# A change to a kernel

A Trainium2 kernel in raw Bass. Each change is traced through the code before it is run; then its result is given, and at the end why.

## The inputs

From the reference program:

~~~python
D_MODEL = 1024
BATCH = 1
SEQ = 256
DEPTH = 2
GRID_W = 64
CTX_LEN = 256
EPS = 1e-6
MIX_WIDTH = D_MODEL
FOURIER_WIDTH = MIX_WIDTH // 4
N_FOURIER_HEADS = 4
FOURIER_HEAD_DIM = FOURIER_WIDTH // N_FOURIER_HEADS
POOL_WIDTH = MIX_WIDTH // 4
POOL_WINDOWS = (2, 4, 8, 16)
POOL_GROUP_DIM = POOL_WIDTH // len(POOL_WINDOWS)
ATTN_WIDTH = MIX_WIDTH // 2
HEAD_DIM = 128
N_Q_HEADS = ATTN_WIDTH // HEAD_DIM
N_KV_HEADS = 2
Q_PER_KV = N_Q_HEADS // N_KV_HEADS
KV_WIDTH = N_KV_HEADS * HEAD_DIM
ROPE_HALF = HEAD_DIM // 2
ROPE_THETA = 10000.0
Q_BLOCK = 128
F_OFF = 0
P_OFF = F_OFF + FOURIER_WIDTH
Q_OFF = P_OFF + POOL_WIDTH
K_OFF = Q_OFF + ATTN_WIDTH
V_OFF = K_OFF + KV_WIDTH
IN_WIDTH = V_OFF + KV_WIDTH
N_EXPERTS = 16
EC_CAPACITY_FACTOR = 2
EXPERT_FF = D_MODEL
CHUNK = 64
D_RWKV = D_MODEL // 2
RWKV_HEAD = 64
RWKV_HEADS = D_RWKV // RWKV_HEAD
LORA_W = 64
LORA_A = 64
LORA_V = 32
LORA_G = 160
RWKV_GN_EPS = 64e-5
D_MLSTM = D_MODEL // 2
MLSTM_HEADS = 4
CONV_W = 4
def setup_inputs(seed=0):
    out = dict(first_inputs(seed))
    for name, value in second_inputs(seed + 1).items():
        if name != "x":
            out[name + "_2"] = value
    return out
def setup_inputs(seed=0):
    import zlib
    import numpy as np
    out = dict(_drawn_inputs(seed))
    spreads = {}
    factors = {'norm1_g': 6.621,
     'norm2_g': 4.078,
     'q_norm_g': 8.0,
     'k_norm_g': 8.0,
     'rw_w_up_2': 3.898,
     'rw_a0_2': 3.094,
     'rw_k_k_2': 197.382,
     'rw_gn_w_2': 58.832,
     'rw_gn_b_2': 129.879,
     'vres_bias_2': 200.0,
     'ml_conv_b_2': 8.0,
     'ml_i_bias_2': 200.0,
     'ml_norm_w_2': 52.93,
     'ffn1_norm_2': 8.0,
     'rw_k_a_2': 3.926,
     'rw_r_k_2': 4.021,
     'vres_down_2': 8.0,
     'vres_up_2': 8.0,
     'ffn2_norm_2': 8.0}
    for name, (base, spread) in spreads.items():
        noise = np.random.default_rng([zlib.crc32(name.encode()), seed]).standard_normal(out[name].shape)
        drawn = base * np.exp(spread * noise) if base else spread * noise
        out[name] = __import__('jax').numpy.asarray(drawn.astype(out[name].dtype))
    for name, factor in factors.items():
        out[name] = (out[name] * factor).astype(out[name].dtype)
    return out
~~~

## The kernel

This version passes the check below. Parts that the changes do not touch are left out, as marked.

~~~python
from contextlib import ExitStack
import numpy as np
import concourse.bass as bass
from concourse import mybir
F32 = mybir.dt.float32
ALU = mybir.AluOpType
ACT = mybir.ActivationFunctionType
AX = mybir.AxisListType
P = 128
D = 1024
KC = D // P
SEQ = 256
TT = SEQ // P
DEPTH = 2
NE = 16
# ... lines 16 to 18 left out
HD = 128
NQ = 4
# ... lines 21 to 27 stand in the diff
TILE = KC * 512
D_FF = 2816
FC = D_FF // P
CH = 64
ZC = 48
# ... lines 33 to 36 left out
    def at(self, n):
        return self.base + n
class Steps:
# ... lines 40 to 44 left out
    def settle(self):
        if self.order.count > 0:
            self.eng.wait_ge(self.order.h, self.order.count)
# ... lines 48 to 50 left out
class Core:
    def __init__(self, nc, ctx):
        self.nc = nc
        self.signals = []
        def sig(name):
# ... lines 56 to 62 stand in the diff
        self.pe = sig("matmuls_ready")
        self.pe2 = sig("down_products_ready")
# ... lines 65 to 79 left out
        self.first = sig("conditioning_landed")
# ... lines 81 to 103 left out
        self.headed = sig("head_products")
        self.opened = sig("output_gate_ready")
# ... lines 106 to 116 left out
        self.chosen = sig("chosen_tokens_ready")
        self.shared = sig("token_shares_ready")
        self.gathered = sig("tokens_gathered")
        self.staged = sig("expert_inputs_ready")
        self.given = sig("shares_turned_and_read")
        self.scattered = sig("expert_outputs_scattered")
# ... lines 123 to 128 stand in the diff
        for s in self.signals:
            s.base = s.count
    def mark(self, ins, s):
        ins.then_inc(s.h, 1)
        s.count += 1
    def load(self, eng, loads, signal=None):
        signal = self.loaded if signal is None else signal
        for place, src in loads:
            eng.dma_start(place, src).then_inc(signal.h, 16)
            signal.count += 16
    def all_loaded(self, eng):
        eng.wait_ge(self.loaded.h, self.loaded.count)
    def place_tiles(self, allowed, opened, shut):
        free, self.home, self.turn, self.due = list(range(SLOTS)) + opened[0], [], [], {}
# ... lines 143 to 149 stand in the diff
                here = [s for s in free if s in allowed(n)]
                if not here:
                    break
                free.remove(here[0])
                loads[here[0]] += 1
                self.home.append(here[0])
                self.turn.append(loads[here[0]])
                self.due.setdefault(used, []).append(n)
    def slot(self, n):
# ... lines 159 to 165 stand in the diff
    def refill(self, sp, n0, count):
        for n in range(n0, n0 + count):
            if n + 1 in self.due:
                sp.wait_ge(self.used.h, n + 1)
                self.follow(sp, n)
    def arrived(self, pe, n):
        pe.wait_ge(self.landed[self.home[n]].h, 16 * self.turn[n])
# ... lines 173 to 179 left out
class Norm:
    def __init__(self, K, X, H, sq, gain, source, eps=EPS):
        self.K, self.X, self.H, self.sq, self.gain, self.source, self.eps = K, X, H, sq, gain, source, eps
        self.sum, self.var, self.r = K.tmp[:, 0:SEQ], K.tmp[:, SEQ:2 * SEQ], K.tmp[:, 2 * SEQ:3 * SEQ]
    def refresh(self, v, c):
        K, x = self.K, self.X[:, c, :]
# ... lines 186 to 191 left out
        K = self.K
# ... lines 193 to 208 left out
        K = self.K
# ... lines 210 to 213 left out
        K, sq = self.K, self.sq
# ... lines 215 to 220 left out
        K = self.K
# ... lines 222 to 224 left out
        K = self.K
# ... lines 226 to 228 left out
    def scalar_root(self, a_):
        K = self.K
        a_.wait_ge(K.turned.h, K.turned.at(1))
# ... lines 232 to 256 stand in the diff
    a_.wait_ge(K.dve.h, K.dve.at(2))
    K.mark(a_.activation(K.tmp[:, 512:512 + n], K.tmp[:, 512:512 + n], ACT.Sqrt), K.act)
def unit_tensor(K, pe, n, bank):
# ... lines 260 to 272 left out
def ada_product(K, pe, sil, n, bank):
    w = K.slot(n).rearrange("p (k f) -> p k f", k=KC)
    for k in range(KC):
        q = 32 * (k % 4)
        m = pe.matmul(K.PS[q:q + 32, bank, :], sil[:, k, :], w[:, k, :], start=k < 4, stop=k >= 4,
                      skip_group_check=True, tile_position=(0, q))
# ... lines 279 to 286 left out
def opening_stage(K, sil, cT, R, H, rows, bias, ada, gain, ga, first):
    nc, n0, N = K.nc, K.eaten, 4
    one = 1 if first else 0
    with nc.Block() as block:
        @block.sync
        def _(sp):
            K.refill(sp, n0, N)
        @block.scalar
        def _(a_):
            if first:
                a_.wait_ge(K.first.h, K.first.count)
                a_.wait_ge(K.dve2.h, K.dve2.at(1))
                K.mark(a_.activation(sil[:, :, 0:2], cT, ACT.Silu), K.act2)
                a_.wait_ge(K.tokens.h, K.tokens.count)
            unit_scalar_head(K, a_, R, H)
            for t in range(N):
                if t == 2:
                    unit_scalar_root(K, a_, 512)
                a_.wait_ge(K.used.h, n0 + t + 1)
                K.mark(a_.activation(rows[:, t * 512:(t + 1) * 512], K.PS[:, t % 2, :], ACT.Copy), K.act2)
# ... lines 307 to 323 left out
        def _(v):
            st = Steps(v, K.dve_order)
            if first:
                K.mark(v.memset(sil, 0.0), K.dve2)
                v.wait_ge(K.tokens.h, K.tokens.count)
            unit_vector(K, v, st, R, H, 512, 7)
            v.wait_ge(K.pe.h, K.pe.at(2))
            st(v.tensor_tensor(ada[:, 0:16, :], columns_of(K, 2, 0, 32), bc(bias[:, 0:16], 2, 2), ALU.add))
            st(v.tensor_scalar(ga, ada[:, 8:16, :], 1.0, None, ALU.add))
            st(v.tensor_tensor(ga, ga, bc(gain, 2, 2), ALU.mult))
    K.eaten += N
    K.end()
def heads_project_stage(K, H, n, ga, shift, sil, groups, loads, zero):
    nc, n0, tiles = K.nc, K.eaten, len(groups)
    jobs = [job for group in groups for job in group]
    with nc.Block() as block:
        @block.sync
        def _(sp):
            K.refill(sp, n0, tiles)
# ... lines 343 to 347 left out
        def made(eng, c):
            t, last, count = place_of[c]
            if last:
                eng.wait_ge(K.used.h, n0 + t + 1)
            else:
                eng.wait_ge(K.pe.h, K.pe.at(count))
# ... lines 354 to 389 left out
        def _(a_):
            for k in range(KC):
                K.mark(a_.activation(H[:, k, SEQ:2 * SEQ], H[:, k, SEQ:2 * SEQ], ACT.Identity, scale=ga[:, k, 1:2],
                                     bias=shift[:, k, 1:2]), K.odd)
            a_.wait_ge(K.dve2.h, K.dve2.at(1))
            K.load(a_, loads)
# ... lines 396 to 414 left out
def head_norm_rope_stage(K, x, sizes, gains, sq, turned, stat):
# ... lines 416 to 419 left out
    with K.nc.Block() as block:
        @block.scalar
        def _(a_):
            for h in range(half, heads):
                K.mark(a_.activation(sq[:, h, 0:sizes[h]], x[:, h, 0:sizes[h]], ACT.Square), K.act2)
            a_.wait_ge(K.dve.h, K.dve.at(2 * half + heads - half + 1))
            K.mark(a_.activation(stat[:, 0:nc_], stat[:, 32:32 + nc_], ACT.Sqrt), K.act)
        @block.tensor
        def _(pe):
            for i, (h, t) in enumerate(cols):
# ... lines 430 to 434 left out
                m = pe.matmul(K.PS[:, 0, i:i + 1], sq[:, h, t * P:(t + 1) * P], K.ones[:, 0:1], start=i == 0, stop=i == nc_ - 1,
                              skip_group_check=True)
# ... lines 437 to 473 left out
def attention_stage(K, q, k, v_, jobs, prob, probT, stat, mix, sil=None, rows=None, NA=0, sums=()):
    nc, n0 = K.nc, K.eaten
# ... lines 476 to 483 left out
    with nc.Block() as block:
# ... lines 485 to 522 left out
        def _(sp):
            K.refill(sp, n0, NA)
# ... lines 525 to 529 left out
        def _(v):
# ... lines 531 to 537 left out
            for i in range(n):
# ... lines 539 to 542 left out
                if i < NA:
                    v.wait_ge(K.used.h, n0 + i + 1)
# ... lines 545 to 622 left out
        def _(v):
            st = Steps(v, K.dve_order)
            v.wait_ge(K.pe.h, K.pe.at(1))
            K.mark(v.tensor_copy(G, K.PS[:, 0:2, :]), K.dve)
            v.wait_ge(K.pe.h, K.pe.at(2))
            K.mark(v.tensor_copy(Dp, K.PS[:, 2:4, 0:SEQ]), K.dve)
            v.wait_ge(K.pe.h, K.pe.at(3))
            K.mark(v.tensor_copy(Y, K.PS[:, 4:6, 0:SEQ]), K.dve)
            v.wait_ge(K.pe.h, K.pe.at(4))
            for c in range(2):
                st.go(v.tensor_scalar(mix[:, 2 + c, t0:t0 + SEQ], K.PS[:, 6, c * 256:(c + 1) * 256],
                                      W["pool_scale"][:, c:c + 1], None, ALU.mult))
            v.wait_ge(K.pe.h, K.pe.at(5))
            st(v.tensor_copy(mix[:, 0:2, t0:t0 + SEQ], K.PS[:, 7, :].rearrange("p (c t) -> p c t", c=2)))
    K.end()
def gather(pe, M, S, g, piece, bank):
    s, half = piece // 2, piece % 2
    for c in range(4):
        for t in range(TT):
            m = pe.matmul(bank[:, c * P:(c + 1) * P], M.Htm[:, s * TT + t, (4 * half + c) * P:(4 * half + c + 1) * P],
                          M.selr[g % 2][:, (t * S + s) * P:(t * S + s + 1) * P], start=c + t == 0, stop=c == 3 and t == TT - 1,
                          skip_group_check=True)
# ... lines 645 to 650 left out
def choose(K, st, v, M, S, g, codes):
    n, pick, chosen = S * TT, M.Pg[g % 2], M.selr[g % 2]
# ... lines 653 to 657 left out
    v.wait_ge(K.chosen.h, K.chosen.count)
# ... lines 659 to 662 left out
def mix_route_stage(K, mix, R, streams, ada, norm2, bias, sil, rows, wr, wr2, M):
    nc, n0, S = K.nc, K.eaten, streams
    n, nt = S * SEQ, S * TT
    shift, scale, gate2 = ada[:, 24:32, :], ada[:, 32:40, :], ada[:, 40:48, :]
    ga = K.ga2
# ... lines 668 to 672 left out
    work, place, code = (K.tmp[0:S * NE, 256 * j:256 * j + 256] for j in (1, 2, 3))
# ... lines 674 to 678 left out
    with nc.Block() as block:
        @block.sync
        def _(sp):
            K.refill(sp, n0, 4)
        @block.tensor
        def _(pe):
# ... lines 685 to 697 left out
            for c in range(KC):
# ... lines 699 to 707 left out
                if c == 0:
                    for k in range(KC):
                        m = pe.matmul(PR[0:2, 400:400 + NE], shift[:, k, :], wr[:, k, :], start=k == 0, stop=k == KC - 1,
                                      skip_group_check=True)
# ... lines 712 to 724 left out
            for i in range(TT):
                m = pe.matmul(PR[0:S * NE, i * P:(i + 1) * P], aff[:, i * S * NE:(i + 1) * S * NE], K.ident, start=i == 0, stop=i == TT - 1,
                              skip_group_check=True)
# ... lines 728 to 736 left out
            pe.wait_ge(K.chosen.h, K.chosen.at(1))
# ... lines 738 to 740 left out
        def _(a_):
# ... lines 742 to 760 left out
            for t in range(2):
                a_.wait_ge(K.used.h, n0 + 2 + t + 1)
# ... lines 763 to 769 left out
        def _(v):
# ... lines 771 to 777 left out
            for c in range(KC):
                if c % 4 < 3:
                    v.wait_ge(K.pe.h, K.pe.at(3 * (c // 4) + c % 4 + 1))
                else:
                    v.wait_ge(K.used.h, n0 + c // 4 + 1)
# ... lines 783 to 793 left out
            v.wait_ge(K.first.h, K.first.at(1))
# ... lines 795 to 801 left out
            v.wait_ge(K.first.h, K.first.at(2))
# ... lines 803 to 822 left out
            for piece in range(1, 2 * S, 2):
                v.wait_ge(K.pe2.h, K.pe2.at(piece + 1))
                for out, src, c, s in expert_columns(M, 0, piece, K.PS[:, piece, :]):
                    st.go(v.tensor_scalar(out, src, ga[:, c, s:s + 1], shift[:, c, s:s + 1], ALU.mult, ALU.add))
            st.settle()
# ... lines 828 to 834 stand in the diff
    def first(e):
        return n0 + (4 + 6 * (e - 1) if e else 0)
    def down(e):
        return n0 + 6 * NE - 2 if e == NE - 1 else first(e + 1) + 4
# ... lines 839 to 850 left out
        return [(g, p, 6 + p % 2) for p in range(a, b)]
# ... lines 852 to 858 stand in the diff
                n = first(e) + 2 * hf
                K.arrived(pe, n)
                K.arrived(pe, n + 1)
                w = [K.slot(n + j).rearrange("p (k f) -> p k f", k=KC) for j in range(2)]
# ... lines 863 to 877 left out
            def down_up(e):
# ... lines 879 to 882 left out
                if e >= 1:
# ... lines 884 to 889 stand in the diff
                        if k == KC - 1:
                            K.mark(m, K.used)
            added = 0
            for e in range(NE + 1):
# ... lines 894 to 905 left out
                for g, piece, i in gathers(e):
                    if g >= 2:
                        pe.wait_ge(K.chosen.h, K.chosen.at(g - 1))
# ... lines 909 to 911 left out
                for g, bank in turns(e):
                    if g >= 2:
                        pe.wait_ge(K.shared.h, K.shared.at(g - 1))
# ... lines 915 to 938 left out
        def _(a_):
# ... lines 940 to 943 left out
            def act_hidden(e):
                for hf in range(2):
                    a_.wait_ge(K.used.h, first(e) + 2 * hf + 2)
                    K.mark(a_.activation(hs[64:64 + S * CAP, hf, :], K.PS[0:S * CAP, hf, :], ACT.Silu), K.act)
            def act_out(e):
                a_.wait_ge(K.used.h, down(e) + 2)
# ... lines 950 to 965 left out
        def _(v):
# ... lines 967 to 971 left out
            def vector_out(e):
                v.wait_ge(K.used.h, down(e) + 2)
# ... lines 974 to 977 left out
            for e in range(NE + 1):
# ... lines 979 to 995 left out
                if e in (2, 6):
                    g = e // 4 + 2
                    if g == 3:
                        v.wait_ge(K.gathered.h, K.gathered.at(2 * S))
# ... lines 1000 to 1005 stand in the diff
    at, out = 0, {}
    for name, width in items:
        out[name] = (at, width)
        at += width
    return out, at
CONST1, N_CONST1 = columns([("ident", P), ("ones", P), ("rotT", P), ("pick", 2), ("dft_d", 256), ("cos", SEQ), ("sin", SEQ),
                            ("iota", CAP)])
# ... lines 1013 to 1019 stand in the diff
    ada, ga1, ga2 = K.small[:, 0:96].rearrange("p (j s) -> p j s", s=2), \
        K.small[:, 96:112].rearrange("p (j s) -> p j s", s=2), K.small[:, 112:128].rearrange("p (j s) -> p j s", s=2)
    sil = K.sil.rearrange("p (k s) -> p k s", k=KC)
    K.ga2 = ga2
    for layer in range(layers):
        last = layer == DEPTH - 1
        n_out = SEQ if last else 2 * SEQ
        streams = n_out // SEQ
        vec = K.vec[:, layer * N_VEC1:(layer + 1) * N_VEC1]
# ... lines 1029 to 1037 left out
        scr = A[:, 10240:12288]
        W = {"dft_n": A[:, 12288:13312].rearrange("p (i s t) -> p i s t", i=2, s=2),
# ... lines 1040 to 1043 left out
        loads = [(W["dft_n"], T["dft_n"]), (W["pool_m"], T["pool_m"]),
# ... lines 1045 to 1071 left out
        M = Arrays()
        M.Htm, M.hs, M.hT = A[:, 0:4096].rearrange("p (i f) -> p i f", i=4), A[:, 4096:5120].rearrange("p (h f) -> p h f", h=2), \
            A[:, 5120:5632].rearrange("p (k s) -> p k s", k=KC)
        M.Pg, M.selr, M.GT = (A[:, 5632:6144], A[:, 11264:11776]), (A[:, 11776:12288], A[:, 16384:16896]), (A[:, 10240:10752], A[:, 10752:11264])
        M.XS = [A[:, 12288 + 2048 * b:14336 + 2048 * b].rearrange("p (k e s) -> p k e s", k=KC, e=4) for b in range(2)]
        M.Y = [K.H[:, 2048 * b:2048 * b + 2048].rearrange("p (s f) -> p s f", s=2) for b in range(2)]
# ... lines 1078 to 1084 stand in the diff
NH = 8
NM = 4
NCH = SEQ // CH
# ... lines 1088 to 1094 stand in the diff
    up = scr[:, 2048:2560].rearrange("p (c t) -> p c t", c=2)
    BODY = 3
    LOOPS = (STEPS - 2) // BODY
    MEAN = 6
    with nc.Block() as block:
# ... lines 1100 to 1123 left out
        def add(pe, j, b, n, wait, first=False, last=False):
            wait(n)
            w = K.slot(n).rearrange("p (c f) -> p c f", c=4)[:, 0:2, :]
            for c in range(2):
                pe.wait_ge(K.dve.h, K.dve.at(0) + 2 * j + c + 1)
                for o in range(KC):
                    m = pe.matmul(K.PS[:, o // 2, (o % 2) * SEQ:(o % 2 + 1) * SEQ], w[:, c, o * P:(o + 1) * P], hid[:, b, c, :],
                                  start=first and c == 0 and o % 2 == 0, stop=last and c == 1 and o % 2 == 1,
                                  skip_group_check=True)
            m.then_inc(K.pe2.h, 1)
        @block.tensor
        def _(pe):
# ... lines 1136 to 1140 left out
            with pe.Fori(0, LOOPS) as i:
                def looped(n):
                    pe.wait_ge(K.landed[K.home[n]].h, 16 * i + 16 * K.turn[n])
# ... lines 1144 to 1149 left out
            pe.sem_inc(K.used.h, 2 * STEPS)
        @block.sync
        def _(sp):
            def hidden_used(j):
# ... lines 1154 to 1159 stand in the diff
            K.follow(sp, n0 + 1)
            add_used(0)
            K.follow(sp, n0 + 2)
            win, wout = K.ffn_src
            with sp.Fori(0, LOOPS - 1) as i:
                for b in range(BODY):
                    hidden_used(BODY * i + b + 2)
                    sp.dma_start(K.slot(n0 + 3 + 2 * b), win[bass.ds(BODY * i + b + 5, 1), :, :]
                                 .rearrange("o p f -> p (o f)")).then_inc(K.landed[K.home[n0 + 3 + 2 * b]].h, 16)
                    add_used(BODY * i + b + 1)
                    sp.dma_start(K.slot(n0 + 4 + 2 * b)[:, 0:2 * D], wout[bass.ds(BODY * i + b + 4, 1), :, :]
                                 .rearrange("o p f -> p (o f)")).then_inc(K.landed[K.home[n0 + 4 + 2 * b]].h, 16)
# ... lines 1172 to 1185 left out
        def _(a_):
            if not headed:
                N.scalar_head(a_)
            N.scalar_root(a_)
            silu(a_, 0)
            silu(a_, 1)
# ... lines 1192 to 1197 stand in the diff
                v.tensor_tensor(sg[:, c, :], K.PS[:, 4 + c, 0:SEQ], N.r, ALU.mult).then_inc(K.linear.h, 1)
                v.tensor_tensor(up[:, c, :], K.PS[:, 4 + c, SEQ:2 * SEQ], N.r, ALU.mult).then_inc(K.dve2.h, 1)
# ... lines 1200 to 1203 left out
        def _(v):
            st = Steps(v, K.dve_order)
            if not headed:
                N.vector_head(v)
            N.vector_sum(v, st, here=not headed)
            N.vector_turn(v, st, MEAN)
            N.ready(v)
            gate(v, 0, 0)
            gate(v, 1, 1)
            with v.Fori(0, LOOPS) as i:
                for b in range(BODY):
                    gate(v, BODY * i + b + 2, (b + 2) % 3)
# ... lines 1216 to 1226 left out
MIX_ORDER = [4 * t + j for t in MIX_TILES for j in range(4)][:-1]
def mixer_stage(K, N, Z, QK, loads, A, vc, causal, VF, layer):
    nc, n0, H = K.nc, K.eaten, N.H
    last = len(MIX_ORDER) - 1
    FIRST = (4, 5, 6, 7)
    MEAN = 0
    spare = (K.tmp[:, 3 * SEQ:4 * SEQ], K.sil, Z[:, ZC - 1, :])
    moved = [12, 13, 14] + list(range(12))
    rest, mu = K.small[:, 208:223], vc("mu")
    taps, w, bias = Z[:, 15:23, :], vc("conv_w"), vc("conv_b")
    rows = slice(32, 32 + NM)
    one, f, n, lf, F_, g, _, em = (A.rows[rows, k * SEQ:(k + 1) * SEQ] for k in range(8))
    M = A.M[rows, :]
# ... lines 1240 to 1242 left out
    def bank(p):
        return FIRST[p] if p < 4 else (1, 2, 3, 0)[p % 4]
    def made(eng, p):
        if p % 4 == 3 or p == last:
            eng.wait_ge(K.used.h, n0 + p // 4 + 1)
        else:
            eng.wait_ge(K.pe.h, K.pe.at(3 * (p // 4) + p % 4 + 1))
    with nc.Block() as block:
        @block.sync
        def _(sp):
            K.load(sp, loads)
            K.refill(sp, n0, len(MIX_TILES))
# ... lines 1255 to 1435 left out
        def _(v):
# ... lines 1437 to 1452 left out
            def decays(h):
                v.wait_ge(K.scored.h, K.scored.at(h + 1))
                if h >= 2:
                    v.wait_ge(K.headed.h, K.headed.at(h - 1))
# ... lines 1457 to 1463 left out
            def keep(h):
                v.wait_ge(K.headed.h, K.headed.at(h + 1))
# ... lines 1466 to 1480 left out
            for p, chunk in enumerate(MIX_ORDER):
# ... lines 1482 to 1555 left out
                if p == 31:
                    v.wait_ge(K.hturned.h, K.hturned.at(1))
                    v.wait_ge(K.opened.h, K.opened.at(1))
# ... lines 1559 to 1594 left out
                        st.go(v.tensor_tensor_scan(C[:, c, :], K.const("keep", CONST2), LD[:, c, :], 0.0, ALU.mult, ALU.add))
# ... lines 1596 to 1609 left out
            v.wait_ge(K.read.h, K.read.at(last + 1))
    K.eaten += len(MIX_TILES)
    K.end()
def out_stage(K, mix, N):
    nc, n0, R = K.nc, K.eaten, N.X
    with nc.Block() as block:
        @block.sync
        def _(sp):
            K.refill(sp, n0, 2)
        @block.tensor
        def _(pe):
            for t in range(2):
                K.arrived(pe, n0 + t)
                w = K.slot(n0 + t).rearrange("p (k f) -> p k f", k=KC)
                for j in range(4):
                    for k in range(KC):
                        m = pe.matmul(K.PS[:, 4 * t + j, 0:SEQ], w[:, k, j * P:(j + 1) * P], mix[:, k, :],
                                      start=k == 0, stop=k == KC - 1)
                    K.mark(m, K.pe if j < 3 else K.used)
        @block.vector
        def _(v):
            for c in range(KC):
                if c % 4 < 3:
                    v.wait_ge(K.pe.h, K.pe.at(3 * (c // 4) + c % 4 + 1))
                else:
                    v.wait_ge(K.used.h, n0 + c // 4 + 1)
                K.mark(v.tensor_tensor(R[:, c, :], K.PS[:, c, 0:SEQ], R[:, c, :], ALU.add), K.fresh)
                N.gained(v, c)
            v.wait_ge(K.scaled.h, K.scaled.at(KC))
        @block.scalar
        def _(a_):
            N.scalar_head(a_)
            a_.wait_ge(K.squared.h, K.squared.at(KC))
    K.eaten += 2
    K.end()
def final_stage(K, N, out):
    PIECES = 2
    per = KC // PIECES
    with K.nc.Block() as block:
        @block.vector
        def _(v):
            st = Steps(v, K.dve_order)
            N.vector_head(v)
            N.vector_turn(v, st, 4)
            v.wait_ge(K.scaled.h, K.scaled.at(KC))
            N.ready(v)
            for i in range(PIECES):
                h = N.H[:, i * per:(i + 1) * per, :]
                K.mark(v.tensor_tensor(h, h, bc(N.r, 1, per), ALU.mult), K.dve)
        @block.scalar
        def _(a_):
            N.scalar_head(a_)
            N.scalar_root(a_)
        @block.tensor
        def _(pe):
            for c in range(KC):
                pe.wait_ge(K.squared.h, K.squared.at(c + 1))
                m = pe.matmul(K.PS[:, 4, 0:SEQ], K.ones, N.sq[:, c, :], start=c == 0, stop=c == KC - 1)
            K.mark(m, K.mean)
        @block.sync
        def _(sp):
            for i in range(PIECES):
                sp.wait_ge(K.dve.h, K.dve.at(i + 1))
                sp.dma_start(out[:, i * per:(i + 1) * per, :], N.H[:, i * per:(i + 1) * per, :]).then_inc(K.stored.h, 16)
            sp.wait_ge(K.stored.h, 16 * PIECES)
    K.end()
def unit(c, h):
    return (h % 2) * NH + (c // 2) * 4 + h // 2
def units(fn):
    last = None
    for c in range(NCH):
        for h in range(NH):
# ... lines 1682 to 1687 stand in the diff
        def _(pe):
            for n, (a, b) in enumerate(((Bt, Q), (Kt, Q), (Kt, R), (Bt, R))):
                m = units(lambda c, i, o, h, f, p: pe.matmul(
                    K.PS[o, 2 * n + h % 2, (unit(c, h) % NH) * CH:(unit(c, h) % NH + 1) * CH], a[f, p, c * CH:(c + 1) * CH],
                    b[f, p, c * CH:(c + 1) * CH], start=unit(c, h) % NH == 0, stop=c >= 2 and p == 3, skip_group_check=True))
                K.mark(m, K.pe)
            for n, a in enumerate((V, Kt, Bt, Q)):
                pe.wait_ge(K.dve.h, K.dve.at(n + 1))
                for i in range(TT):
                    for c in range(4):
                        m = pe.transpose(K.PS[:, 2 * n + i, c * P:(c + 1) * P], a[:, c, i * P:(i + 1) * P], K.ident)
                K.mark(m, K.pe)
        @block.vector
        def _(v):
            for n, (out, mask) in enumerate(((LT, K.strict), (MT, K.strict), (RK, K.incl), (RB, K.incl))):
                v.wait_ge(K.pe.h, K.pe.at(n + 1))
                K.mark(v.tensor_tensor(out, K.PS[:, 2 * n:2 * n + 2, :].rearrange("p i (h t) -> p (i h) t", h=NH),
                                       bc(mask, 1, TT * NH), ALU.mult), K.dve)
            v.wait_ge(K.dve.h, K.dve.at(4))
        @block.scalar
        def _(a_):
            for n, out in enumerate((Vt, Ktt, Btt, Qtt)):
                a_.wait_ge(K.pe.h, K.pe.at(5 + n))
                K.mark(a_.activation(out, K.PS[:, 2 * n:2 * n + 2, :], ACT.Copy), K.act)
            a_.wait_ge(K.act.h, K.act.at(4))
    K.end()
def rwkv_inverse_stage(K, LT, X, XT, Pr, off, levels, eye, MT, Vt, Qtt, MV, U, XQ):
# ... lines 1715 to 1718 left out
    with K.nc.Block() as block:
# ... lines 1720 to 1752 left out
        def _(a_):
            for b in range(1, LEVELS):
                for g in range(2):
                    a_.wait_ge(K.pe.h, K.pe.at(4 * b - 1 + g))
                    K.mark(a_.activation(of(Pr, g), K.PS[:, g, :].rearrange(flat, h=NH), ACT.Copy), K.act)
                if b == 1:
                    a_.wait_ge(K.pe2.h, K.pe2.at(1))
                    K.mark(a_.activation(MV, K.PS[:, 6:8, :], ACT.Copy), K.act2)
            a_.wait_ge(K.act.h, K.act.at(2 * LEVELS - 2))
# ... lines 1762 to 1778 stand in the diff
                for g in range(2):
                    pe.wait_ge(K.dve.h, K.dve.at(2 * b + g))
                    K.mark(product(0, off, X, g), K.pe)
                for g in range(2):
                    pe.wait_ge(K.act.h, K.act.at(2 * b - 1 + g))
                    if b < LEVELS - 1:
# ... lines 1785 to 1795 stand in the diff
def recurrence_stage(K, XQ, R, RK, RB, Vt, Ktt, Btt, U, SA, S, Y, wend, sq, gn_w, gn_b, BON, G, YA, YB, H, r, gates, late, out):
    nc, n0 = K.nc, K.eaten
    GATES, BRANCH = n0 + 1, n0 + 2
    LATE_BANKS, A_BANKS = (0, 1, 6, 7), (0, 1, 2, 5)
    ga, gb = gates[:, 0:KC, :], gates[:, KC:2 * KC, :]
# ... lines 1801 to 1803 left out
    def split(a):
        return a.rearrange("p (a b v) -> p b a v", b=2, v=CH)
    with nc.Block() as block:
        @block.sync
        def _(sp):
            K.refill(sp, n0, 3)
        @block.tensor
        def _(pe):
# ... lines 1812 to 1820 left out
            def gate(j):
# ... lines 1822 to 1875 left out
        def _(a_):
            for b in range(2):
                K.mark(a_.activation(gb[:, 4 * b:4 * b + 4, :], gb[:, 4 * b:4 * b + 4, :], ACT.Sigmoid), K.opened)
            for c in early:
                K.mark(a_.activation(ga[:, c, :], ga[:, c, :], ACT.Sigmoid), K.opened)
            s = K.small[:, 128 + 16:128 + 32]
            a_.wait_ge(K.normed.h, K.normed.at(1))
            K.mark(a_.activation(s, s, ACT.Sqrt), K.vrooted)
            for j, c in enumerate(late):
                a_.wait_ge(K.lateread.h, K.lateread.at(j + 1))
                K.mark(a_.activation(ga[:, c, :], ga[:, c, :], ACT.Sigmoid), K.opened)
            a_.wait_ge(K.opened.h, K.opened.at(2 + KC))
        @block.vector
        def _(v):
            st = Steps(v, K.dve_order)
            def weigh_b(j):
                if j < KC - 1:
                    v.wait_ge(K.beside.h, K.beside.at(j + 1))
                else:
                    v.wait_ge(K.used.h, n0 + 1)
                v.wait_ge(K.opened.h, K.opened.at(1 + j // 4))
                K.mark(v.tensor_tensor(gb[:, j, :], K.PS[:, 6 + j % 2, 0:SEQ], gb[:, j, :], ALU.mult), K.besideread)
            def read_gate(j):
                if j < 3:
                    v.wait_ge(K.late.h, K.late.at(j + 1))
                else:
                    v.wait_ge(K.used.h, GATES + 1)
                K.mark(v.tensor_tensor(ga[:, late[j], :], K.PS[:, LATE_BANKS[j], 0:SEQ], r, ALU.mult), K.lateread)
            for c in range(NCH):
# ... lines 1905 to 1933 left out
                v.wait_ge(K.dve.h, K.dve.at(3 * c + 3 if c < NCH - 1 else 3 * c + 2))
# ... lines 1935 to 1961 left out
            v.wait_ge(K.opened.h, K.opened.at(2 + KC))
            v.wait_ge(K.besideread.h, K.besideread.at(KC))
            for j in range(KC):
                if j < KC - 1:
                    v.wait_ge(K.headed.h, K.headed.at(j + 1))
                else:
                    v.wait_ge(K.used.h, BRANCH + 1)
# ... lines 1969 to 1974 left out
def block2(K, T, layers=DEPTH):
    nc, m = K.nc, K.main
    chunks = "p (c t) -> p c t"
    X = m[:, 4096:6144].rearrange(chunks, c=KC)
    H = m[:, 0:2048].rearrange(chunks, c=KC)
    Z = m[:, 6144:6144 + ZC * SEQ].rearrange(chunks, c=ZC)
    F0 = 6144 + ZC * SEQ
# ... lines 1982 to 1990 left out
    vec = K.vec
    def vc(name):
        at, w = VEC2[name]
        return vec[:, at:at + w]
    K.strict, K.incl, K.heads64 = K.const("strict", CONST2), K.const("incl", CONST2), K.const("heads64", CONST2)
    K.ident, K.ones = K.const("ident", CONST2), K.const("ones", CONST2)
    causal = K.const("causal", CONST2).rearrange("p (i t) -> p i t", i=TT)
    H2 = m[:, 2048:4096].rearrange(chunks, c=KC)
    sq = Z[:, 40:48, :]
# ... lines 2000 to 2007 stand in the diff
        mixed = norm("mix", "products")
# ... lines 2009 to 2011 left out
        a.wa, a.gu, a.gu2, a.G = aux[:, 0:512], aux[:, 512:1024], aux[:, 1024:1536], c4(aux[:, 1536:2560])
        a.vd, a.vu = aux[:, 2560:2816].rearrange("p (k f) -> p k f", k=KC), aux[:, 2816:3328]
        a.low, a.M = aux[:, 3328:3584], aux[:, 3584:3840]
# ... lines 2015 to 2021 left out
        a.vg, a.sq = c4(array(F0 + 2064)), z3
        a.gcol = K.small[:, 152:160].rearrange("p (i h) -> p i h", h=NM)
        a.ecol = K.small[:, 160:168].rearrange("p (i h) -> p i h", h=NM)
        a.mean = K.small[:, 128:136].rearrange("p (i h) -> p i h", h=NM)
# ... lines 2026 to 2032 stand in the diff
        mixer_stage(K, mixed, Z, QK, loads, a, vc, causal, VF, layer)
        def mat(a):
            return a.rearrange("p (u t) -> p u t", u=TT * NH)
# ... lines 2036 to 2040 left out
        rwkv_inverse_stage(K, mat(z3), mat(f0), mat(d1), mat(z1), mat(z2), K.const("levelsT", CONST2).rearrange("p (b t) -> p b t", b=6),
                           K.const("eye2", CONST2), mat(z4), tok(e0), tok(s3), tok(z4), tok(z1), c4(z2))
        S = Z[:, 12, :].rearrange("p (a v) -> p a v", a=4)
        recurrence_stage(K, c4(z2), c4(z0), mat(z5), mat(f2), tok(e0), tok(e1), tok(s2), tok(z1), tok(z4), S, tok(d0), wend, z3,
                         vc("gn_w"), vc("gn_b"), c4(f1), a.G, c4(z0), Z[:, 15:19, :], H, mixed.r, Z[:, 31:47, :],
# ... lines 2046 to 2055 stand in the diff
    L = DEPTH
    w, mu = I["w_in_2"], I["shift_mu_2"]
# ... lines 2058 to 2064 left out
    first = [(0, 1536), (1536, 1664), (1664, 1792), (1792, 1824)]
# ... lines 2066 to 2079 left out
        T[n] = c(I[n + "_2"])
    T["br_a"], T["br_b"] = col_tiles(I["br_a_2"], D)[:, 0], col_tiles(I["br_b_2"], D)[:, 0]
    T["mix_out"] = col_tiles(I["w_out_2"])
def build_tiles(K, T, layers1=DEPTH, layers2=DEPTH):
    for layer in range(layers1):
        w_in, ada = ([(TILE, T[name][layer, t]) for t in range(n)] for name, n in (("w_in", 3), ("ada_w", 12)))
        K.tiles += ada[0:4] + w_in[0:2] + ada[4:6] + w_in[2:3] + ada[6:10]
        K.tiles += [(TILE, T["w_out"][layer, t]) for t in range(2)] + ada[10:12]
        gu = [[(TILE, w[layer, e, h]) for h in range(2) for w in (T["gate"], T["up"])] for e in range(NE)]
        dn = [[(TILE, T["down"][layer, e, h]) for h in range(2)] for e in range(NE)]
        K.tiles += gu[0]
# ... lines 2091 to 2096 stand in the diff
            for j in range(1, FC // 2):
                t += [(TILE, win[layer, j]), (2 * D, wout[layer, j - 1])]
# ... lines 2099 to 2108 left out
def program(nc, *args, layers1=DEPTH, layers2=DEPTH):
    T = dict(zip(INS, args[:-1]))
    out = args[-1]
    with ExitStack() as ctx:
        K = Core(nc, ctx)
        def sb(name, width):
            return ctx.enter_context(nc.sbuf_tensor(name, [P, width], F32))
        ring = sb("weight_ring", SLOTS * TILE)
        main = sb("main", 4096 + 4096 + WORK)
        K.R = main[:, 0:4096]
        K.H = main[:, 4096:8192]
        K.work = main[:, 8192:8192 + WORK]
        K.HW = main[:, 4096:4096 + 8192]
        K.main = main[:, :]
        shared = sb("constants", N_CONST2 + 3840)
        consts, spare = shared[:, 0:N_CONST2], N_CONST2 + 3840 - TILE
        assert N_CONST1 <= spare
        K.vec = sb("vectors", max(DEPTH * N_VEC1, N_VEC2))[:, :]
        K.small = sb("small", 384)[:, :]
# ... lines 2128 to 2134 stand in the diff
            return consts[:, at:at + w]
        K.ident, K.ones, K.rotT, K.pick, K.dft_d = (const(n) for n in ("ident", "ones", "rotT", "pick", "dft_d"))
        K.cos, K.sin, K.iota = const("cos"), const("sin"), const("iota")
        K.const = const
        build_tiles(K, T, layers1, layers2)
# ... lines 2140 to 2147 stand in the diff
            @block.sync
            def _(sp):
                K.load(sp, [(K.tmp[:, 0:16], T["cT"]), (consts[:, 0:N_CONST1], T["consts1"]),
                            (K.vec[:, 0:DEPTH * N_VEC1].rearrange("p (l c) -> p l c", l=DEPTH), T["vec1"].rearrange("l p c -> p l c"))], K.first)
                R = K.R.rearrange("p (k t) -> p k t", k=KC)
# ... lines 2153 to 2163 stand in the diff
    rot = np.zeros((P, P))
    for half in (0, 64):
# ... lines 2166 to 2193 left out
    c["keep"] = np.tile(t % CH != 0, (P, 1))
    consts = [np.concatenate([c[name].astype(np.float32) for name in table], 1) for table in (CONST1, CONST2)]
# ... lines 2196 to 2204 left out
def host_layout(np, I):
# ... lines 2206 to 2208 left out
    def col_tiles(w, width=512):
# ... lines 2210 to 2214 left out
        L, k, _ = w.shape
# ... lines 2216 to 2220 left out
    T = {}
# ... lines 2222 to 2229 left out
        T[name] = col_tiles(I[name])
    T["gate"], T["up"], T["down"] = col_tiles(I["w_gate"]), col_tiles(I["w_up"]), col_tiles(I["w_down"])
# ... lines 2232 to 2248 left out
~~~

## The check

Each version is built for the chip and then run in the instruction-level simulator with its race detector on. The run must end, and the outputs must be finite and agree with the reference within bounds. A version can fail by a data race, a semaphore race, a deadlock, NaN or inf, wrong values, a read of memory that it has not written, or a refusal by the build. The simulator fills memory that was never written with NaN and refuses most reads of bytes that still belong to an earlier tile.

## Change 1, to the kernel above

~~~diff
--- before.py
+++ after.py
@@ -21,7 +21,7 @@
 NKV = 2
 IN_W = 1536
 SLOTS = 6
-SPARE, MIXED = 6, 7
+SPARE, MIXED, ONCE = 6, 7, 8
 ROUTED = 17
 TILES1 = ROUTED + 6 * NE
 MIX = 6144
@@ -56,7 +56,7 @@
             s = Signal(nc, ctx, name)
             self.signals.append(s)
             return s
-        self.landed = [sig(f"weights_landed_{k}") for k in range(SLOTS + 2)]
+        self.landed = [sig(f"weights_landed_{k}") for k in range(SLOTS + 3)]
         self.used = sig("weights_used")
         self.loaded = sig("small_loads_landed")
         self.stored = sig("output_stored")
@@ -123,6 +123,8 @@
         self.added = sig("residual_updated")
         self.late = sig("late_gate_products")
         self.lateread = sig("late_gates_read")
+        self.rest = sig("second_half_landed")
+        self.split = set()
         self.tiles = []
         self.eaten = 0
     def end(self):
@@ -143,7 +145,7 @@
         loads = [0] * len(self.places)
         for used in range(len(self.tiles) + 1):
             if used > 0:
-                free += [self.home[used - 1]] + opened.get(used, [])
+                free += [s for s in self.home[used - 1:used] if s != ONCE] + opened.get(used, [])
                 free = [s for s in free if s not in shut.get(used, [])]
             while len(self.home) < len(self.tiles):
                 n = len(self.home)
@@ -159,7 +161,11 @@
         return self.places[self.home[n]]
     def issue(self, sp, n):
         width, s = self.tiles[n]
-        sp.dma_start(self.slot(n)[:, 0:width], s).then_inc(self.landed[self.home[n]].h, 16)
+        first = width // 2 if n in self.split else width
+        sp.dma_start(self.slot(n)[:, 0:first], s[:, 0:first]).then_inc(self.landed[self.home[n]].h, 16)
+        if first < width:
+            sp.dma_start(self.slot(n)[:, first:width], s[:, first:width]).then_inc(self.rest.h, 16)
+            self.rest.count += 16
     def follow(self, sp, n):
         for m in self.due.get(n + 1, ()):
             self.issue(sp, m)
@@ -232,25 +238,6 @@
         K.mark(a_.activation(self.r, self.r, ACT.Sqrt), K.rooted)
     def ready(self, eng):
         eng.wait_ge(self.K.rooted.h, self.K.rooted.at(1))
-def load_stage(K, loads):
-    with K.nc.Block() as block:
-        @block.scalar
-        def _(a_):
-            K.load(a_, loads)
-            K.all_loaded(a_)
-    K.end()
-def prefetch_stage(K, loads, zero=None):
-    with K.nc.Block() as block:
-        if zero is not None:
-            @block.vector
-            def _(v):
-                K.mark(v.memset(zero, 0.0), K.dve)
-        @block.scalar
-        def _(a_):
-            if zero is not None:
-                a_.wait_ge(K.dve.h, K.dve.at(1))
-            K.load(a_, loads)
-    K.end()
 def unit_scalar_head(K, a_, src, dst):
     K.mark(a_.activation(dst[:, KC // 2:, :], src[:, KC // 2:, :], ACT.Square), K.act)
 def unit_scalar_root(K, a_, n):
@@ -828,7 +815,7 @@
             v.wait_ge(K.shared.h, K.shared.at(2))
     K.eaten += 4
     K.end()
-def moe_stage(K, M, R, ga, shift, gate, streams):
+def moe_stage(K, M, R, ga, shift, gate, streams, layer, loads):
     n0, S = K.eaten, streams
     hs, hT = M.hs, M.hT
     TURNED, GIVEN = 2, 6
@@ -852,7 +839,11 @@
     with K.nc.Block() as block:
         @block.sync
         def _(sp):
-            K.refill(sp, n0, 6 * NE)
+            K.refill(sp, n0, 6 * NE // 2)
+            if loads:
+                sp.wait_ge(K.chosen.h, K.chosen.at(2))
+                K.load(sp, loads)
+            K.refill(sp, n0 + 6 * NE // 2, 6 * NE // 2)
         @block.tensor
         def _(pe):
             def gate_up(e, hf):
@@ -884,6 +875,8 @@
                     pe.wait_ge(K.dve2.h, K.dve2.at(S * e))
                 w = [K.slot(n + j).rearrange("p (k f) -> p k f", k=KC) for j in range(2)]
                 for k in range(KC):
+                    if k == KC // 2 and n + 1 in K.split:
+                        pe.wait_ge(K.rest.h, 16 * (layer + 1))
                     for j in range(2):
                         m = pe.matmul(K.PS[64 * j:64 * j + S * CAP, 3 + j, :], hT[:, k, 0:S * CAP], w[j][:, k, :],
                                       start=k == 0, stop=k == KC - 1, tile_position=(0, 64 * j))
@@ -1000,6 +993,8 @@
                     choose(K, st, v, M, S, g, M.codes[:, 0:S * TT * NE])
                     share(K, v, M, S, g)
             v.wait_ge(K.added.h, K.added.at(2 * done))
+            if loads:
+                K.all_loaded(v)
     K.eaten += 6 * NE
     K.end()
 def columns(items):
@@ -1013,7 +1008,7 @@
 CONST2, N_CONST2 = columns([("ident", P), ("ones", P), ("heads64", P), ("strict", CH), ("incl", CH), ("levelsT", 6 * CH),
                             ("eye2", CH), ("causal", TT * SEQ), ("keep", SEQ)])
 VEC1, N_VEC1 = columns([("ada_b", 48), ("norm1", KC), ("norm2", KC), ("qg", 1), ("kg", 1), ("pool_scale", 2)])
-def block1(K, T, layers=DEPTH, parts=99):
+def block1(K, T, loads, layers=DEPTH):
     nc, A = K.nc, K.work
     R = K.R.rearrange("p (k t) -> p k t", k=KC)
     H = K.H.rearrange("p (k t) -> p k t", k=KC)
@@ -1078,7 +1073,7 @@
         M.aff, M.codes, M.r = K.small[:, 256:320], K.small[:, 320:384], K.tmp[:, 36:40]
         mix_route_stage(K, mix, R, streams, ada, vc("norm2"), vc("ada_b"), sil, A[:, 10752:11776].rearrange("p (i f) -> p i f", i=2), wr,
                         scr[:, 0:256].rearrange("p (s k e) -> p s k e", s=2, k=KC), M)
-        moe_stage(K, M, R, ga2, ada[:, 24:32, :], ada[:, 40:48, :], streams)
+        moe_stage(K, M, R, ga2, ada[:, 24:32, :], ada[:, 40:48, :], streams, layer, loads if last else [])
 VEC2, N_VEC2 = columns([("ffn1", KC), ("mix", KC), ("mu", 15), ("w0", 4), ("a0", 4), ("k_k", 4), ("k_a", 4), ("r_k", 4), ("gn_w", 4),
                         ("gn_b", 4), ("vres_b", 4), ("conv_w", 32), ("conv_b", 8), ("ml_norm", 4), ("ffn2", KC), ("gates_b", 1),
                         ("final", KC)])
@@ -1088,7 +1083,7 @@
 GN_EPS = 64e-5
 ML_EPS = 1e-5
 EXP_M_HALF = float(np.exp(-0.5))
-def ffn_stage(K, N, scr, headed):
+def ffn_stage(K, N, scr, headed, loads=()):
     nc, n0, STEPS, H = K.nc, K.eaten, FC // 2, N.H
     hid = scr[:, 0:3 * 512].rearrange("p (b c t) -> p b c t", b=3, c=2)
     sg = scr[:, 1536:2048].rearrange("p (c t) -> p c t", c=2)
@@ -1154,6 +1149,7 @@
                 sp.wait_ge(K.pe.h, 2 * j + K.pe.at(2))
             def add_used(j):
                 sp.wait_ge(K.pe2.h, 1 * j + K.pe2.at(1))
+            K.load(sp, loads)
             hidden_used(0)
             K.follow(sp, n0)
             hidden_used(1)
@@ -1192,6 +1188,8 @@
             with a_.Fori(0, LOOPS) as i:
                 for b in range(BODY):
                     silu(a_, BODY * i + b + 2)
+            if loads:
+                K.all_loaded(a_)
         def gate(v, j, b):
             for c in range(2):
                 v.wait_ge(K.pe.h, 2 * j + K.pe.at(c + 1))
@@ -1682,6 +1680,14 @@
             o, f = (c % 2) * CH, (h % 2) * CH
             last = fn(c, c // 2, slice(o, o + CH), h, slice(f, f + CH), h // 2)
     return last
+def paired_units(fn):
+    last = None
+    for i in range(TT):
+        for h in range(NH):
+            for c in (2 * i, 2 * i + 1):
+                o, f = (c % 2) * CH, (h % 2) * CH
+                last = fn(c, i, slice(o, o + CH), h, slice(f, f + CH), h // 2)
+    return last
 def rwkv_matrices_stage(K, Q, R, Kt, Bt, V, LT, MT, RK, RB, Vt, Ktt, Btt, Qtt):
     with K.nc.Block() as block:
         @block.tensor
@@ -1762,17 +1768,17 @@
         @block.tensor
         def _(pe):
             def product(bank, a, b, g):
-                for c in range(NCH):
-                    o = slice((c % 2) * CH, (c % 2) * CH + CH)
+                for i in range(TT):
                     for p in range(4):
-                        u = unit(c, 2 * p + g)
-                        m = pe.matmul(K.PS[o, bank + g, (u % NH) * CH:(u % NH + 1) * CH], a[o, u, :], b[o, u, :],
-                                      start=u % NH == 0, stop=c >= 2 and p == 3, skip_group_check=True)
+                        for c in (2 * i, 2 * i + 1):
+                            o, u = slice((c % 2) * CH, (c % 2) * CH + CH), unit(c, 2 * p + g)
+                            m = pe.matmul(K.PS[o, bank + g, (u % NH) * CH:(u % NH + 1) * CH], a[o, u, :], b[o, u, :],
+                                          start=u % NH == 0, stop=c >= 2 and p == 3, skip_group_check=True)
                 return m
             pe.wait_ge(K.dve.h, K.dve.at(1))
             for g in range(2):
                 K.mark(product(0, off, X, g), K.pe)
-            K.mark(units(lambda c, i, o, h, f, p: pe.matmul(
+            K.mark(paired_units(lambda c, i, o, h, f, p: pe.matmul(
                 K.PS[o, 6 + i, h * CH:(h + 1) * CH], MT[o, unit(c, h), :], Vt[o, i, h * CH:(h + 1) * CH],
                 start=h == 0, stop=h == NH - 1, skip_group_check=True)), K.pe2)
             for b in range(1, LEVELS):
@@ -1785,11 +1791,11 @@
                         product(2, XT, Pr, g)
                     K.mark(product(4, Pr, XT, g), K.pe)
             pe.wait_ge(K.dve.h, K.dve.at(2 * LEVELS + 1))
-            K.mark(units(lambda c, i, o, h, f, p: pe.matmul(
+            K.mark(paired_units(lambda c, i, o, h, f, p: pe.matmul(
                 K.PS[f, 2 + c % 2, (2 * p + i) * CH:(2 * p + i + 1) * CH], Qtt[o, i, h * CH:(h + 1) * CH],
                 XT[o, unit(c, h), :], start=i + p == 0, stop=c >= 2 and p == 3, skip_group_check=True)), K.pe)
             pe.wait_ge(K.act2.h, K.act2.at(1))
-            K.mark(units(lambda c, i, o, h, f, p: pe.matmul(
+            K.mark(paired_units(lambda c, i, o, h, f, p: pe.matmul(
                 K.PS[o, i, h * CH:(h + 1) * CH], XT[o, unit(c, h), :], MV[o, i, h * CH:(h + 1) * CH],
                 start=h == 0, stop=h == NH - 1, skip_group_check=True)), K.pe)
     K.end()
@@ -2000,8 +2006,6 @@
     def norm(name, source, h=H):
         return Norm(K, X, h, sq, vc(name), source)
     for layer in range(layers):
-        if layer > 0:
-            load_stage(K, [])
         K.ffn_src = (T["f1_in"][layer], T["f1_out"][layer])
         start = K.R.rearrange("p (k t) -> p k t", k=KC)[:, :, 0:SEQ]
         ffn_stage(K, norm("ffn1", "products" if layer > 0 else start), m[:, F0:F0 + 2560], False)
@@ -2026,7 +2030,8 @@
         a.var = K.small[:, 136:144]
         a.den = K.small[:, 144:152].rearrange("p (i h) -> p i h", h=NM)
         wend = a.wend = K.small[:, 176:192].rearrange("p (a c) -> p a c", a=4)
-        loads = [(a.wa[0:64, :], T["rw_w_up"][layer]), (a.wa[64:128, :], T["rw_a_up"][layer]), (a.gu, T["rw_g_up"][layer, 0:P, :]),
+        loads = [(K.const("keep", CONST2), T["consts2"][:, CONST2["keep"][0]:])] if layer == 0 else []
+        loads += [(a.wa[0:64, :], T["rw_w_up"][layer]), (a.wa[64:128, :], T["rw_a_up"][layer]), (a.gu, T["rw_g_up"][layer, 0:P, :]),
                  (a.gu2[0:32, :], T["rw_g_up"][layer, P:P + 32, :])]
         if layer > 0:
             loads += [(a.vd, T["vres_down"][layer - 1].rearrange("(k p) f -> p k f", p=P)), (a.vu[0:32, :], T["vres_up"][layer - 1])]
@@ -2046,10 +2051,8 @@
                          [4 * MIX_LATE + j - 31 for j in range(4)], H)
         second = norm("ffn2", None, H2)
         out_stage(K, H, second)
-        if layer + 1 < layers:
-            prefetch_stage(K, [(vec[:, 0:N_VEC2], T["vec2"][layer + 1])])
         K.ffn_src = (T["f2_in"][layer], T["f2_out"][layer])
-        ffn_stage(K, second, m[:, F0:F0 + 2560], True)
+        ffn_stage(K, second, m[:, F0:F0 + 2560], True, [(vec[:, 0:N_VEC2], T["vec2"][layer + 1])] if layer + 1 < layers else [])
     final_stage(K, norm("final", "products"), K.out)
 def host_layout2(np, I, T, fm, col_tiles, ffn_tiles, row_tiles):
     c = np.ascontiguousarray
@@ -2091,6 +2094,7 @@
         for e in range(1, NE):
             K.tiles += gu[e] + dn[e - 1]
         K.tiles += dn[NE - 1]
+        K.split.add(len(K.tiles) - 1)
     for layer in range(layers2):
         def ffn(win, wout):
             t = [(TILE, win[layer, 0])]
@@ -2128,7 +2132,7 @@
         K.tmp = sb("tmp", 1024)[:, :]
         K.sil = sb("conditioning", 256)[:, :]
         K.aux = shared[:, N_CONST2:N_CONST2 + 3840]
-        K.places = [ring[:, TILE * s:TILE * (s + 1)] for s in range(SLOTS)] + [shared[:, spare:spare + TILE], K.work[:, MIX:MIX + TILE]]
+        K.places = [ring[:, TILE * s:TILE * (s + 1)] for s in range(SLOTS)] + [shared[:, spare:spare + TILE], K.work[:, MIX:MIX + TILE], K.H]
         K.PS = ctx.enter_context(nc.psum_tensor("banks", [P, 8, 512], F32))[:, :, :]
         def const(name, table=CONST1):
             at, w = table[name]
@@ -2140,8 +2144,8 @@
         block = layers1 * TILES1
         def allowed(n):
             more = [SPARE] if n < block else []
-            return list(range(SLOTS)) + more + ([MIXED] if n < block and n % TILES1 >= ROUTED else [])
-        K.place_tiles(allowed, {0: [SPARE], **{TILES1 * layer + ROUTED - 2: [MIXED] for layer in range(layers1)}},
+            return list(range(SLOTS)) + more + ([MIXED, ONCE] if n < block and n % TILES1 >= ROUTED else [])
+        K.place_tiles(allowed, {0: [SPARE], **{TILES1 * layer + ROUTED - 2: [MIXED, ONCE] for layer in range(layers1)}},
                       {TILES1 * (layer + 1): [MIXED] for layer in range(layers1)})
         K.out = out
         with nc.Block() as block:
@@ -2153,11 +2157,9 @@
                 K.load(sp, [(R[:, :, 0:SEQ], T["xT"]), (R[:, :, SEQ:], T["ctxT"])], K.tokens)
                 K.follow(sp, -1)
         K.end()
-        if layers1:
-            block1(K, T, layers1)
-        if layers2:
-            load_stage(K, [(consts[:, 0:N_CONST2], T["consts2"]), (K.vec[:, 0:N_VEC2], T["vec2"][0])])
-            block2(K, T, layers2)
+        keep, _ = CONST2["keep"]
+        block1(K, T, [(consts[:, 2 * P:keep], T["consts2"][:, 2 * P:keep]), (K.vec[:, 0:N_VEC2], T["vec2"][0])], layers1)
+        block2(K, T, layers2)
 def host_constants(np):
     f = np.float64
     c = {"ident": np.eye(P), "ones": np.ones((P, P)), "heads64": np.kron(np.eye(2), np.ones((64, 64)))}
~~~

### Trace

1. Hunks in order.
   - Constants: `ONCE = 8`. `landed` grows to 9 signals. Signal `rest` and set `split` are new.
   - `place_tiles`: a tile homed in ONCE no longer frees its slot.
   - `issue`: a split tile goes as two DMAs, the second on `rest`.
   - `load_stage` and `prefetch_stage` are removed.
   - `moe_stage`: sync refills 48 tiles, waits on `chosen.at(2)`, issues the loads and refills 48 more. PE waits on `rest` at k = 4, and vector waits on `loaded`.
   - `ffn_stage`: sync issues loads and scalar waits for them.
   - `paired_units` and `product`: new matmul order in banks 0-7.
   - Block 2: `keep` loads in the layer 0 mixer, and `vec2` loads in the second ffn.
   - `places` gains `K.H`. `allowed` and the opened table gain ONCE. The constants load is cut to `2 * P:keep`.

2. Placement, layer 0. The tiles before the experts are 4+2+2+1+4 = 13, then 2 `w_out`, then 2 `ada`, so 17 = ROUTED. Seven slots (0-5 and SPARE) are in turn, so at used 14 tiles 0..20 are placed. At used 15, `free` is [home[14], MIXED, ONCE]. Tile 21 takes home[14], 22 takes MIXED and 23 takes ONCE, each passing `n % TILES1 >= ROUTED`. In layer 1 at used 128 the same happens to 134, 135 and 136. `landed[8]` reaches 16, then 32, against turns 1 and 2. The list of 9 signals matches the 9 places.

3. Does dropping ONCE from `free` upset the others? The slice `self.home[used - 1:used]` holds one entry. Used 24 frees nothing, so the lookahead returns to u+7. MIXED now carries tiles 22, 31, 39, ..., 111 where it carried 22, 30, ..., 110. Tile 111 is used at 112, tile 119 may not take MIXED, and the shut at 113 removes it from `free`. MIXED never stays with a tile past the shut.

4. Is `K.H` free while tile 23 lies there? It is 4096 wide, exactly TILE. In `moe_stage` it is `M.Y`, whose first writers wait on `K.used.h, down(e) + 2`. For e = 0 that is n0+8+2 = 27. Tile 23 is the first tile of `gate_up(1, 1)`, counted as used by 25. The PE page of the Trainium skill says matmuls start and complete in program order, so at 27 the read is over and the write of Y is ordered.

5. Could `mix_route_stage` touch `K.H` after used 15? The DMA is issued from its own refill, following the second `w_out` tile. Its arguments include `mix`, R, rows, `wr`, `wr2` and M. `MIX = 6144` names the place of MIXED in the work area, opened at the same point. Printed scratch is `K.tmp` and work columns; `K.H` enters only through `M.Y`. Several bodies (685 to 822) and the line defining `mix` are left out, so a scratch use of Y there cannot be excluded. No printed line shows one. For layer 1, layer 0's readers of Y ended with its block.

6. Split tiles. `K.split.add(len(K.tiles) - 1)` gives 112 and 225. `down(15)` is n0+94, so `n + 1` is 17+95 = 112 and 130+95 = 225. The first DMA covers columns 0:2048, which is k = 0..3 of `(k f)` with f = 512. The second covers k = 4..7, and PE waits on `rest` at `k == KC // 2` for 16, then 32. Can two rest DMAs be in flight together? Tile 225 is placed more than 100 uses after PE took 112's wait. One increment source per value remains. The slot is reloaded only after `used` covers all 8 k.

7. `issue` now slices every source as `s[:, 0:first]`. Destinations are `[128, width]`, and the loop form `win[...]` is laid out `o p f`, so each tile source is two-dimensional. Legal.

8. Constants loaded inside the last MoE: columns 256:1472 (keep starts at 384+128+384+64+512 = 1472). Both tables begin with `ident` and `ones`, which PE still uses and which are untouched. The overwritten names are `rotT, pick, dft_d, cos, sin, iota`. Only `iota` plausibly serves `choose`. Vector calls it at e = 2 and 6, giving g = 2 and 3, and PE's `K.chosen.at(g - 1)` fixes one mark per call, so `at(2)` is the last choice. The body of `choose` is partly hidden, but it waits for its own mark, and `share` follows with shares. `vec1` is not read by the MoE: `ga2` and `ada` are in `K.small`.

9. Can that wait block? The first refill ends after waiting for used n0+48. The choice at e = 6 lies around down(6) = n0+44 and needs no tile beyond those issued, since lookahead is about 7. The vector never needs the constants before `all_loaded(v)`. That wait is traced after the sync body, so its count includes both loads. No cycle.

10. `keep` is columns 1472:1728, and SPARE begins at N_CONST2-256 = 1472. Loading it with the others in the last MoE would hit a live tile; it goes later, in the mixer of layer 0. `allowed` bars SPARE for n ≥ 226, and block 1 is over. Its reader is the scan at 1595. The vector's wait is not printed; the scan takes `LD`, the decay array. If that comes from PE products of `a.wa`, loaded by the same call, a cumulative `loaded` wait there would order it. That chain is unseen.

11. The ffn load of `vec2[1]`. `second` uses its gain in `out_stage` through `N.gained`; with `headed` True the ffn skips the head. The old prefetch also began before this ffn, but the closing facts are the skipped head and the block boundary. `a_` now waits with the full count, replacing the removed `load_stage(K, [])`. The next reader is in the following block.

12. Matmul orders. In `product`, u % 8 = 4i+p, so `start` falls only on i = 0, p = 0, once for partitions 0-63 (c = 0) and once for 64-127 (c = 1). The PSUM page of the Trainium skill says clearing is per bank and written quadrants, so neither clears the other. In MV and U the start is h = 0, first in each (bank i, half o). For XQ, banks 2 and 3 by c % 2 and halves f by h % 2 start at i+p = 0, first in each.

13. Do paired neighbours collide? c even and odd use different row tiles. In XQ they write different banks. In the others they share a bank but lie in different quadrants. The skill quotes a vendor warning against different row tiles in one bank, yet measures the error for one bank × quadrant. The finding is no overlap of quadrants. Every mark stays on the last matmul issued, which completes last.

14. Weighing: no printed line gives a fault. The riskiest new access is tile 23 landing in `K.H`, closed against Y by `K.used.h, down(e) + 2`. The hidden mixing code and the hidden order for `keep` leave a possible race. The forecast is a pass.

Verdict before the run: it passes the check (chance of passing: 80 in 100).

### Result

The version failed with a data race.

~~~text
RaceCondition: Single-core race (core 0)
READ(main) without proper synchronization with prior op WRITE(main) that updates small_loads_landed to 272, but this READ only waited on small_loads_landed >= 256. The prior op is SDMA packets on HWDGE queue of SP (qSPDynamicHW) engines 0,1,2,3,4,5,6,7,8,9,10,11,12,13,14,15 (#192 on engine 0).
Prior Instruction I-5041 :  SP DMACopy wait:S[chosen_tokens_ready]>=8 out=[dt.float32@main_set+20480:[[25088, 128], [1, 1024]]] in=[dt.float32@in_dft_n_set:[[1024, 128], [1, 1024]]] queue=qSPDynamicHW mode=Copy oob_is_err=True cce_op=AluOpType.bypass single_packet=False ant_dge_precooked=True  update:S[small_loads_landed]+=16
Current Instruction I-5737 :  PE Matmult wait:S[weights_landed_5]>=368 out=[dt.float32@banks_set+512:[[4096, 32], [1, 512]]] in=[dt.float32@weight_ring_set+16384:[[24576, 128], [1, 512]], dt.float32@main_set+20480:[[25088, 128], [1, 32]]] start_tensor_calc=True stop_tensor_calc=False tile_size=(128, 32) tile_position=(0, 0) 
~~~

## Trying a fix

The message pairs SP DMA I-5041, which waited on chosen_tokens_ready >= 8, with a PE matmul reading main at 20480; small_loads_landed would have to reach 272, and the read is ordered only after 256. The DMA's source is in_dft_n_set, not the constants. The change named a parameter of block1 `loads`, but the layer body assigns `loads = [(W["dft_n"], T["dft_n"]), ...` before the call with `loads if last else []`. The last MoE therefore reloads the first block's weights. 20480 = 8192 + 12288 is column 12288 of K.work, where W["dft_n"] and M.XS[0] both lie, so live expert inputs are overwritten. The consts2 and vec2 loads are lost too. The caller's list needs a name of its own at signature and call; moving the wait would keep the wrong transfers. No other printed stage reassigns its parameter.

~~~diff
--- before.py
+++ after.py
@@ -1009,5 +1009,5 @@
                             ("eye2", CH), ("causal", TT * SEQ), ("keep", SEQ)])
 VEC1, N_VEC1 = columns([("ada_b", 48), ("norm1", KC), ("norm2", KC), ("qg", 1), ("kg", 1), ("pool_scale", 2)])
-def block1(K, T, loads, layers=DEPTH):
+def block1(K, T, closing_loads, layers=DEPTH):
     nc, A = K.nc, K.work
     R = K.R.rearrange("p (k t) -> p k t", k=KC)
@@ -1074,5 +1074,5 @@
         mix_route_stage(K, mix, R, streams, ada, vc("norm2"), vc("ada_b"), sil, A[:, 10752:11776].rearrange("p (i f) -> p i f", i=2), wr,
                         scr[:, 0:256].rearrange("p (s k e) -> p s k e", s=2, k=KC), M)
-        moe_stage(K, M, R, ga2, ada[:, 24:32, :], ada[:, 40:48, :], streams, layer, loads if last else [])
+        moe_stage(K, M, R, ga2, ada[:, 24:32, :], ada[:, 40:48, :], streams, layer, closing_loads if last else [])
 VEC2, N_VEC2 = columns([("ffn1", KC), ("mix", KC), ("mu", 15), ("w0", 4), ("a0", 4), ("k_k", 4), ("k_a", 4), ("r_k", 4), ("gn_w", 4),
                         ("gn_b", 4), ("vres_b", 4), ("conv_w", 32), ("conv_b", 8), ("ml_norm", 4), ("ffn2", KC), ("gates_b", 1),
~~~

The last MoE now issues the two transfers built in program, into constant columns 256:1472 and K.vec, and leaves M.XS alone. These destinations are exercised for the first time: a hidden MoE reader of a constant after the last choice would race, and so might the scan of keep, whose wait is not printed. The value 8 fits two choices in routing and two in MoE per layer, so iota should be free. A pass is likelier than not. Chance of passing: 83 in 100.

The patched version passed the check.

The pass confirms that the lost list was the fault and bears out the forecast for the constants, `K.vec` and `keep` in the simulator; the patched version was not run on a chip. The rename cures the fault, adds no wait and gives up no part of the change. The forecast's split of 8 into "two choices in routing and two in MoE per layer" rests partly on left-out lines, since the routing calls are not printed.

## Why change 1 failed

In Python an assignment in a function body rebinds a parameter of the same name, so a later call passes the new value. The rule comes from the language and the printed code; the message shows the unordered write and read that follow.

Before the change, `block1` had no such parameter and `moe_stage` issued no small loads. `load_stage` brought in the second block's tables only after `block1` had ended.

A chip would be harmed: the last MoE's reload of the first block's weights overwrites live expert inputs.

The trace in hindsight. Step 8 went wrong: "Constants loaded inside the last MoE: columns 256:1472". It took the list at the call of `block1` for the list at `moe_stage`, without following the name through the printed body between them.

Step 9's "its count includes both loads" falls with it, since the list passed was another one. Its claim that the wait on `chosen` cannot block holds. Step 14's "no printed line gives a fault" is false, and its named risks, tile 23 in `K.H` and the order for `keep`, are not what the message reports. The patched version keeps both of those accesses and passes.

To carry over. When a change adds a parameter to a function and uses it or passes it on in the body, search the body before that point for assignments to that name. Then work out the destination columns from the value that really reaches the call.
